# Hybrid network of attention, RWKV, cross-attention, conformer and feed-forward blocks

A Trainium2 kernel in Tile, and a series of changes to it. Each change is traced through the code, then its result is given.

The kernel runs the listed parts in order, with the residual held as eight `[P, S]` tiles `k.x`. Linear layers split each float32 operand into a high and a low `F32R` tile, and TensorE accumulates their products in PSUM. In `first_block`, `token_major` fills `V` and `gate`, `feature_major` fills the query and key tiles, `stick_breaking` uses some of them, and the generator `compress` builds the weights and values of the compressed attention branch in two steps. `qknorm` leaves its second half as a closure in `late`, and the next half of a `feature_major` call or an explicit pop runs it. Tile derives semaphores from the order in which the code records reads and writes, and frees a slot once all accessors of its tile are done.

## The inputs

The reference program's inputs, by name, type and shape:

~~~text
x: float32 [1, 512, 1024]
norm_mix: float32 [1, 1024]
norm_mlp: float32 [1, 1024]
w_in: float32 [1, 1024, 2956]
qk_gain_nsa: float32 [1, 4, 64]
qk_gain_dil: float32 [1, 2, 64]
cmp_pe: float32 [1, 2, 32, 64]
cmp_w1: float32 [1, 2, 2048, 128]
cmp_w2: float32 [1, 2, 128, 64]
w_out: float32 [1, 768, 1024]
w_up: float32 [1, 1024, 4096]
w_down: float32 [1, 4096, 1024]
mem_2: float32 [1, 256, 1024]
mem_norm_g_2: float32 [1024]
norm_mix_g_2: float32 [2, 1024]
norm_xattn_g_2: float32 [2, 1024]
norm_ffn_g_2: float32 [2, 1024]
final_norm_g_2: float32 [1024]
rwkv_mu_2: float32 [1, 6, 1024]
rwkv_w_r_2: float32 [1, 1024, 1024]
rwkv_w_k_2: float32 [1, 1024, 1024]
rwkv_w_v_2: float32 [1, 1024, 1024]
rwkv_w_o_2: float32 [1, 1024, 1024]
rwkv_w0_2: float32 [1, 1024]
rwkv_w1_2: float32 [1, 1024, 64]
rwkv_w2_2: float32 [1, 64, 1024]
rwkv_a0_2: float32 [1, 1024]
rwkv_a1_2: float32 [1, 1024, 64]
rwkv_a2_2: float32 [1, 64, 1024]
rwkv_g1_2: float32 [1, 1024, 160]
rwkv_g2_2: float32 [1, 160, 1024]
rwkv_k_k_2: float32 [1, 1024]
rwkv_k_a_2: float32 [1, 1024]
rwkv_r_k_2: float32 [1, 16, 64]
rwkv_ln_g_2: float32 [1, 1024]
rwkv_ln_b_2: float32 [1, 1024]
rwkv_v0_2: float32 [0, 1024]
rwkv_v1_2: float32 [0, 1024, 32]
rwkv_v2_2: float32 [0, 32, 1024]
conv_w_in_2: float32 [1, 1024, 2048]
conv_b_in_2: float32 [1, 2048]
conv_dw_2: float32 [1, 31, 1024]
conv_dw_b_2: float32 [1, 1024]
conv_ln_g_2: float32 [1, 1024]
conv_ln_b_2: float32 [1, 1024]
conv_w_out_2: float32 [1, 1024, 1024]
conv_b_out_2: float32 [1, 1024]
xattn_w_q_2: float32 [2, 1024, 1024]
xattn_w_kv_2: float32 [2, 1024, 2048]
xattn_w_o_2: float32 [2, 1024, 1024]
ffn_w_in_2: float32 [2, 1024, 5632]
ffn_dw_2: float32 [2, 3, 5632]
ffn_w_out_2: float32 [2, 2816, 1024]
~~~

## The kernel

This version passes the check below. Parts that the changes do not touch are left out, as marked.

~~~python
import numpy as np
from contextlib import ExitStack, contextmanager
from itertools import zip_longest
import concourse.bacc as bacc
import concourse.bass as bass
import concourse.tile as tile
from concourse import mybir
from concourse.bass_utils import run_bass_kernel_spmd
F32 = mybir.dt.float32
F32R = mybir.dt.float32r
BF = mybir.dt.bfloat16
AF = mybir.ActivationFunctionType
ALU = mybir.AluOpType
AX = mybir.AxisListType
PSUM = bass.MemoryType.PSUM
P = 128
S = 512
D = 1024
KT = 8
NEG = -1e30
def fm(v):
    return np.asarray(v).reshape(-1, P).T
def pack(w, nb, kb=8):
    K, N = w.shape
# ... lines 25 to 58 left out
BF_CONSTS = ("m_causal", "m_strict", "m_band", "m4", "m4c", "m16", "m16c") + tuple(f"lv{i}" for i in range(6))
R_CONSTS = ("ident", "negtri", "negone")
def slopes():
    i = np.arange(1, 11, dtype=np.float32)
    return np.exp2(-8.0 * i / 10).astype(np.float32)
# ... lines 64 to 154 left out
class K:
    def __init__(self, ctx, tc, I, at):
        self.tc, self.nc, self.I, self.at = tc, tc.nc, I, at
        nc = self.nc
        e = lambda **k: ctx.enter_context(tc.tile_pool(**k))
        self.pool = lambda s, **k: s.enter_context(tc.tile_pool(reuse_waits="tile", **k))
# ... lines 161 to 163 left out
        self.head = self.cp.tile([P, KT], F32, name="head")
# ... lines 165 to 167 left out
        self.vecs = self.cp.tile([P, nv], F32, name="vecs")
        self.c = {}
        self.epsc = {}
        for i, (key, v) in enumerate(((1e-6, 1e-6), (64e-5, 64e-5), (1e-5, 1e-5), ("lnh", -np.log(2.0)),
                                      ("lnk", 14 * np.log(2.0)))):
            t = self.cp.tile([P, 1], F32, name=f"eps{i}")
# ... lines 174 to 176 left out
    def constants(self, pool, tags):
# ... lines 178 to 181 left out
        call = self.cp.tile([P, nf], F32, name="call")
# ... lines 183 to 188 left out
        ball = self.cp.tile([P, len(BF_CONSTS) * P], BF, name="ball")
        for i, k in enumerate(BF_CONSTS):
            self.c[k] = ball[:, i * P:i * P + P]
        for q in (3, 0, 1, 2):
            raw = pool.tile([P, 4 * P], F32, name=tags[q % 2])
# ... lines 194 to 196 left out
            if q == 3:
                for i, k in enumerate(R_CONSTS):
                    b = self.cp.tile([P, P], F32R, name="r_" + k)
# ... lines 200 to 204 left out
        b = self.cp.tile([P, P], BF, name="b_ident")
# ... lines 206 to 210 left out
    def v(self, name, i=0, rows=slice(0, P)):
        o, n = self.at[name]
        return self.vecs[rows, o + i:o + i + 1]
    def load_x(self):
        self.gain, self.xs = None, []
        self.xs_ = ExitStack()
        xp = self.pool(self.xs_, name="x", bufs=1, side="right")
        self.x = []
        for k in range(KT):
            self.x.append(xp.tile([P, S], F32, name=f"x{k}"))
# ... lines 221 to 225 left out
    def psum(self, s, n, name="mm"):
        self.mm = self.pool(s, name=name, bufs=n, space=PSUM)
    def wpool(self, s, n=2, raw=2, side=None):
        self.wh = self.pool(s, name="wh", bufs=n, side=side)
        self.wr = self.pool(s, name="wr", bufs=raw, side=side)
    @contextmanager
    def queued(self, ins):
        with ExitStack() as s:
            for i in ins:
                s.enter_context(self.tc.issue_after(i.ins))
            yield
    def weights(self, src, n, lo_on=None, cut=1, before=None):
        nc = self.nc
        w = src.shape[-1]
        hi = self.wh.tile([P, w], F32R, name="whi")
        lo = self.wh.tile([P, w], F32R, name="wlo")
        for q in range(cut):
            if before:
                before(q)
            m = slice(q * w // cut, (q + 1) * w // cut)
            raw = self.wr.tile([P, w // cut], F32, name="raw")
            self.last_load = nc.sync.dma_start(raw, src[:, m])
            a = nc.scalar.copy(hi[:, m], raw)
            b = (lo_on or nc.vector).tensor_tensor(lo[:, m], raw, hi[:, m].bitcast(F32), op=ALU.subtract)
        self.last_split = a, b
        return hi.rearrange("p (k n) -> p k n", n=n), lo.rearrange("p (k n) -> p k n", n=n)
    def stacked(self, src, n, rows):
        nc = self.nc
        w = src.shape[-1]
        hi = self.wh.tile([P, w], F32R, name="whi")
        raw = self.wr.tile([P, w], F32, name="raw")
# ... lines 257 to 262 left out
        lo = self.wh.tile([P, w - n], F32R, name="wlo")
        low(lo, slice(0, P), slice(0, w - n))
        return hi, lo
    def split(self, pool, src, tag, gain=None, shape=None, bufs=None):
        nc = self.nc
        hi = pool.tile(shape or [P, S], F32R, name=tag + "h", bufs=bufs)
        lo = pool.tile(shape or [P, S], F32R, name=tag + "l", bufs=bufs)
# ... lines 270 to 281 left out
    def lin_fm(self, w, xs, m, n=P, order=None, nt=S, ps=None):
        if ps is None:
            ps = self.mm.tile([P, S], F32, name="ps")[:, :nt]
        wh, wl = w
        last = len(xs) - 1
        for k, (xh, xl) in enumerate(xs):
            kk = order[k] if order else k
            self.mm3(ps, wh[:, kk, m * P:m * P + n], wl[:, kk, m * P:m * P + n], xh, xl, k == 0, k == last)
        return ps
    def lin_outer(self, ws, xs, order=None):
        pss = [self.mm.tile([P, S], F32, name="ps") for _ in range(2 * len(ws))]
# ... lines 293 to 300 left out
    def lin_tm(self, w, xs, n, outer=False):
        wh, wl = w
        last = len(xs) - 1
        for tiles in [range(4)] if outer else [[i] for i in range(4)]:
            pss = [self.mm.tile([P, S], F32, name="ps")[:, :n] for _ in tiles]
# ... lines 306 to 310 left out
    def rstd_from(self, pool, ps, tag, n=S, eps=1e-6, out=None, scale=1.0, bias="lnh", bufs=1):
        nc = self.nc
        tile = lambda nm: pool.tile([P, n], F32, name=tag + ("_t" if bufs == 2 else nm), bufs=bufs)
# ... lines 314 to 326 left out
    def open_linear(self, pad=0):
        self.lin_ = self.lin_ or ExitStack()
        self.xg = self.pool(self.lin_, name="xg", bufs=1)
        if pad:
            self.xg.tile([P, pad // 4], F32, name="pad")
        if self.ahead:
            self.wr = Turns([self.wr, self.pool(self.lin_, name="wr", bufs=1)])
        else:
            self.wpool(self.lin_)
    def next_norm(self, gain):
        self.gain, self.xs, self.acc = gain, [], None
    def norm_x(self, i, c=slice(0, S)):
        if self.gain:
            self.xs.append(self.split(self.xg, self.x[i], f"xg{i}", gain=self.v(self.gain, i)))
        q = self.xg.tile([P, S], F32, name="rms_t", bufs=2) if i else self.st.tile([P, S], F32, name="rms")
# ... lines 342 to 353 left out
    def squares(self, pool=None, tag="rms_t"):
        return pool or self.xg, self.acc, ("", tag)
    def rms(self, tiles, pool):
        return self.rms_end(self.rms_begin(tiles, pool))
    def rms_begin(self, tiles, pool, tags=("rms_a", "rms_t"), eng=None):
        nc = self.nc
        acc = None
        for k, x in enumerate(tiles):
            q = pool.tile([P, S], F32, name=tags[k > 0], bufs=2 if k else 1)
# ... lines 363 to 368 left out
    def rms_end(self, sums):
        pool, acc, tags = sums
        self.rstd = out = self.st.tile([P, S], F32, name="rms")
        ps = self.mm.tile([P, S], F32, name="ps")
# ... lines 373 to 376 left out
    def __init__(self, t):
        self.t, self.at, self.n = t, {}, 0
    def tile(self, shape, dt=F32, name=None, bufs=1):
        if name not in self.at:
            self.at[name] = self.n
            self.n += shape[1]
        return self.t[:shape[0], self.at[name]:self.at[name] + shape[1]]
class Turns:
    def __init__(self, pools):
        self.pools, self.n = pools, {}
    def tile(self, shape, dt, name):
        i = self.n[name] = self.n.get(name, -1) + 1
        return self.pools[i % len(self.pools)].tile(shape, dt, name=name)
def first_block(ctx, k):
# ... lines 391 to 397 left out
    V = keep.tile([P, 4, 896], F32, name="V")
    qa = keep.tile([66, 10, S], F32, name="qa")
    ka = keep.tile([66, 8, S], F32, name="ka")
    kc = keep.tile([66, 32], F32, name="kc")
    gate = keep.tile([P, 4, 12], F32, name="gate")
    rcol = keep.tile([P, 8], F32, name="rcol")
    gcm = keep.tile([P, 4, 4], F32, name="gcm")
    gcv = gate.rearrange("p i (h b) -> p i h b", b=3)
    sq = [keep.tile([P, S], F32, name=f"sq{i}") for i in range(3)]
    sk = [keep.tile([P, S], F32, name=f"sk{i}") for i in range(3)]
    stk = [keep.tile([P, S], F32, name=f"stk{i}") for i in range(2)]
# ... lines 409 to 414 left out
    def finish(o, i):
        ys[i] = k.split(yp, o, f"y{i}")
    def stick_breaking(pr):
        ap = sbp
        o = op.tile([P, S], F32, name="o")
        for h in range(2):
            r = hs[h]
            vcol = slice((2 * pr + h) * 64, (2 * pr + h) * 64 + 64)
            spl = []
            for j in (3, 2, 1, 0):
                n = S - P * j
                z = sp.tile([P, S], F32, name="s")
                nc.tensor.matmul(z[:, :n], sk[pr][r, j * P:j * P + P], sq[pr][r, j * P:], start=True, stop=False)
                nc.tensor.matmul(z[:, :P], c["b_ident"], c["m_strict"], start=False, stop=True)
                t = ap.tile([P, S], F32, name="sb_t")
                nc.scalar.activation(t[:, :n], z[:, :n], AF.Abs)
                nc.scalar.activation(t[:, :n], t[:, :n], AF.Exp, scale=-1.0)
                nc.scalar.activation(t[:, :n], t[:, :n], AF.Ln, bias=1.0)
                g = t[:, :n] if n > P else ap.tile([P, n], F32, name=f"sb_g{j}")
                nc.vector.scalar_tensor_tensor(g, z[:, :n], 0.0, t[:, :n], op0=ALU.max, op1=ALU.add)
                gh = None
                if n > P:
                    g, gh = k.split(ap, g, f"sb_{j}", shape=[P, n])[::-1]
                spl.append((j, g, gh))
                for jj, gg, ggh in spl:
                    m = S - P * jj
                    off = n - m
                    wt = "negtri" if jj == j else "negone"
                    last = jj == j
                    if m > P:
                        nc.tensor.matmul(z[:, off:n], c["r_" + wt], gg, start=False, stop=False, skip_group_check=True)
                        nc.tensor.matmul(z[:, off:n], c["r_" + wt], ggh, start=False, stop=last, skip_group_check=True)
                    else:
                        nc.tensor.matmul(z[:, off:n], c[wt], gg, start=False, stop=last, skip_group_check=True)
                a = ap.tile([P, S], F32, name="sb_a")
                nc.scalar.activation(a[:, :n], z[:, :n], AF.Exp)
                nc.tensor.matmul(o[r, j * P:], V[:, j, vcol], a[:, :n], start=(j == 3), stop=(j == 0), skip_group_check=True)
        t = ap.tile([P, S], F32, name="sb_a")
        nc.scalar.copy(t, o)
        nc.sync.dma_start(ysc[pr], t)
    with ExitStack() as s1:
# ... lines 456 to 473 left out
        def qknorm(ps, gains, outs, scale=1.0):
            raw = xp.tile([P, S], F32, name="rms_t", bufs=2)
            nc.vector.tensor_tensor(raw, ps, k.rstd, op=ALU.mult)
            s = tp.tile([P, S], F32, name="sq_qk", bufs=1)
            nc.scalar.activation(s, raw, AF.Square)
            def rest():
                ms = k.mm.tile([P, S], F32, name="ps")
# ... lines 481 to 487 left out
        gq = keep.tile([P, 2], F32, name="gq")
        nc.vector.tensor_scalar(gq[:, 0:1], k.v("gn0"), 0.125, None, op0=ALU.mult)
        nc.vector.tensor_scalar(gq[:, 1:2], k.v("gd0"), 0.125, None, op0=ALU.mult)
        def token_major(b, w=None):
            n = 256 if b < 3 else 140
            m = min(n, 896 - b * 256)
            w = w or k.weights(k.I["w_in_tm"][b] if b < 3 else k.I["w_in_tl"], n, cut=2)
            for i, ps in enumerate(k.lin_tm(w, xs, n, outer=b == 0)):
                if b + i == 0:
                    k.rms_end(sums)
                    psc = k.mm.tile([P, S], F32, name="ps")
                    for j in range(4):
                        nc.tensor.transpose(psc[:, j * P:j * P + P], k.rstd[:, j * P:j * P + P], c["ident"])
                    nc.vector.tensor_copy(rcol[:, :4], psc.rearrange("p (i q) -> p i q", q=P)[:, :, 0])
                nc.scalar.activation(V[:, i, b * 256:b * 256 + m], ps[:, :m], AF.Copy, scale=rcol[:, i:i + 1])
                if b == 3:
                    nc.scalar.activation(gate[:, i], ps[:, 128:140], AF.Copy, scale=rcol[:, i:i + 1])
            if b == 3:
                k.tables(nc.scalar.activation(gate, gate, AF.Sigmoid))
        def feature_major(b, w=None):
            rstd = k.rstd
            w = w or k.weights(k.I["w_in_fm"][b], 256, cut=2)
            for m in range(2):
                f = 2 * b + m
                ps = k.lin_fm(w, xs, m)
                while late:
                    late.pop()()
                if f < 6 and m == 0:
                    nc.vector.scalar_tensor_tensor(sq[b], ps, 0.125, rstd, op0=ALU.mult, op1=ALU.mult)
                elif f < 6:
                    nc.vector.tensor_tensor(sk[b], ps, rstd, op=ALU.mult)
                elif f < 8:
                    h = (f - 6) * 2
                    qknorm(ps, [gq[r, 0:1] for r in hs], [qa[0:64, h], qa[0:64, h + 1]])
                elif f == 8:
                    for j in range(2):
                        r = hs[j]
                        nc.vector.tensor_tensor(stk[j][0:64], ps[r], rstd[r], op=ALU.mult)
                        nc.gpsimd.tensor_copy(stk[j][64:128, 0:S - 1], stk[j][0:64, 1:S])
                elif f == 9:
                    qknorm(ps, [k.v("gn2", 0, hs[0]), k.v("gn3", 0, hs[1])], [ka[0:64, 0], ka[0:64, 1]])
                elif f < 13:
                    h = 4 + (f - 10) * 2
                    qknorm(ps, [gq[r, 1:2] for r in hs], [qa[0:64, h], qa[0:64, h + 1]])
                else:
                    h = 2 + (f - 13) * 2
                    qknorm(ps, [k.v("gd1", 0, r) for r in hs], [ka[0:64, h], ka[0:64, h + 1]])
        def room(name):
            return yp.tile([P, S], F32R, name=name).bitcast(F32)
        def compress():
            cut = Cut(room("y2h"))
            w2 = room("y2l")[:, :128].rearrange("p (a b) -> p a b", b=64)
            nc.sync.dma_start(w2.rearrange("p a b -> p (a b)"), k.I["cmp_w2"])
            ps = op.tile([P, S], F32, name="o")
            for j in range(2):
                rhs = room("y0h").rearrange("p (l n) -> p l n", n=32)
                o0, _ = k.at[f"pe{j}"]
                src = bass.AP(tensor=stk[j].tensor, offset=stk[j].offset, ap=[list(stk[j].ap[0]), [2, 16], [16, 31]])
                nc.vector.tensor_tensor(rhs[:, :, :31], src,
                                        k.vecs[:, o0:o0 + 16].unsqueeze(2).to_broadcast([P, 16, 31]), op=ALU.add)
                for l in range(16):
                    if l % 4 == 0:
                        w1 = room(("y0l", "y1h", "y1l")[l // 4 % 3]).rearrange("p (b c) -> p b c", c=P)
                        nc.sync.dma_start(w1.rearrange("p b c -> p (b c)"),
                                          k.I["cmp_w1"][:, (j * 16 + l) * P:(j * 16 + l + 4) * P])
                    nc.tensor.matmul(ps[:, 32 * j:32 * j + 31], w1[:, l % 4], rhs[:, l, :31], start=(l == 0), stop=(l == 15))
            hid = cut.tile([P, 64], name="hid").rearrange("p (j n) -> p j n", n=32)
            k.tables(nc.scalar.activation(hid[:, :, :31], ps[:, :64].rearrange("p (j n) -> p j n", n=32)[:, :, :31],
                                          AF.Gelu_apprx_tanh))
            ps = op.tile([P, S], F32, name="o")
            nc.tensor.matmul(ps[:64, :31], w2[:, 0], hid[:, 0, :31], start=True, stop=True)
            nc.tensor.matmul(ps[:31, 64:128], hid[:, 1, :31], w2[:, 1], start=True, stop=True)
            kraw = cut.tile([64, 31], name="kraw")
            nc.scalar.copy(kraw, ps[:64, :31])
            ksq = cut.tile([64, 31], name="ksq")
            nc.scalar.activation(ksq, ps[:64, :31], AF.Square)
            vc = cut.tile([31, 64], name="vc")
            nc.scalar.copy(vc, ps[:31, 64:128])
            ps = op.tile([P, S], F32, name="o")
            nc.tensor.matmul(ps[:, :31], c["blk64"][0:64, :], ksq, start=True, stop=True)
            y = k.rstd_from(cut, ps[:, :31], "ckn", 31)
            nc.vector.scalar_tensor_tensor(kc[0:64, :31], kraw, k.v("gn1", 0, hs[0]), y[0:64],
                                           op0=ALU.mult, op1=ALU.mult)
            yield
            for i in range(4):
                nc.vector.tensor_scalar(gcm[:, i], gcv[:, i, :, 0], c["has_cmp"][:, i:i + 1], None, op0=ALU.mult)
            ps = op.tile([P, S], F32, name="o")
            pv = ps.rearrange("p (h i n) -> p h i n", h=4, i=4)
            for h in range(4):
                for i in range(4):
                    nc.tensor.matmul(pv[:, h, i, :31], qa[:, h, i * P:i * P + P], kc[:, :31], start=True, stop=True)
            s3 = keep.tile([P, S], F32, name="stk0").rearrange("p (a n) -> p a n", n=32)
            sc = s3.rearrange("p (h i) n -> p h i n", h=4)
            mc = c["m_cmp"].rearrange("p (i n) -> p i n", n=32)
            for h in range(4):
                nc.vector.tensor_tensor(sc[:, h, :, :31], pv[:, h, :, :31], mc[:, :, :31], op=ALU.add)
            cm = cut.tile([P, 16], name="cm")
            nc.vector.tensor_reduce(cm, s3[:, :, :31], axis=AX.X, op=ALU.max)
            nc.vector.tensor_tensor(s3[:, :, :31], s3[:, :, :31], cm.unsqueeze(2).to_broadcast([P, 16, 31]), op=ALU.subtract)
            nc.scalar.activation(s3[:, :, :31], s3[:, :, :31], AF.Exp)
            cl = cut.tile([P, 16], name="cl")
            nc.vector.tensor_reduce(cl, s3[:, :, :31], axis=AX.X, op=ALU.add)
            nc.vector.reciprocal(cl, cl)
            nc.vector.tensor_tensor(cl.rearrange("p (h i) -> p h i", h=4), cl.rearrange("p (h i) -> p h i", h=4),
                                    gcm.rearrange("p i h -> p h i"), op=ALU.mult)
            nc.vector.tensor_tensor(s3[:, :, :31], s3[:, :, :31], cl.unsqueeze(2).to_broadcast([P, 16, 31]), op=ALU.mult)
            yield sc, vc
        token_major(0, w)
        feature_major(0, wf)
        sps.close()
        op = e(s0, name="fb_o", bufs=1, space=PSUM)
        sp = e(s0, name="fb_s", bufs=3, space=PSUM)
        k.psum(sps, 4)
        stick_breaking(0)
        token_major(1)
        feature_major(1)
        mem = mem_begin(k, mp, xp, tp, rcol[:, 4:6])
        feature_major(2)
        stick_breaking(1)
        stick_breaking(2)
        feature_major(4)
        token_major(3)
        feature_major(3)
        comp = compress()
        next(comp)
        token_major(2)
        while late:
            late.pop()()
        sc, vc = next(comp)
        for b in range(5, 8):
            feature_major(b)
# ... lines 619 to 622 left out
    def pair(srcs, dsts, o, vs, start, stop):
        for src, dst, copy in zip(srcs, dsts, (nc.scalar.copy, nc.vector.tensor_copy)):
            last = copy(dst, src)
        for h in range(2):
            i = nc.tensor.matmul(o[hs[h]], vs[h], dsts[h], start=start, stop=stop, skip_group_check=True)
            if h == 0:
                tc.add_manual_dep(i.ins, last.ins.name, mybir.DependencyInfo(
                    mybir.DependencyClass.Sync, mybir.DependencyReason.DATA), reason="both heads")
    def transpose_pv(probs, o, vsl, starts, stop):
        js = sorted({j for _, j in probs[0]}, reverse=True)
        for j in js:
# ... lines 634 to 636 left out
            for h in range(2):
                pt = sp.tile([P, S], F32, name="s")
# ... lines 639 to 641 left out
                dst.append(ap.tile([P, S], F32, name="pts", bufs=4)[:, :n * P])
            pair(pts, dst, o[:, lo * P:(lo + n) * P], [V[:, j, v] for v in vsl],
                 starts and j == js[0], stop and j == js[-1])
    for pr in range(2):
        o = op.tile([P, S], F32, name="o")
        pts, dst = [], []
        for hh in range(2):
            pt = sp.tile([P, S], F32, name="s")
# ... lines 650 to 652 left out
            dst.append(ap.tile([P, S], F32, name="p3", bufs=4)[:31])
        pair(pts, dst, o, [vc, vc], True, True)
        for br in range(2):
            probs = [{}, {}]
            for hh in range(2):
                h = 2 * pr + hh
                nm = ap.tile([P, 4], F32, name="nm", bufs=4)
                l = ap.tile([P, 4], F32, name="l", bufs=4)
                p = [ap.tile([P, (i + 1) * P], F32, name=f"p{i}", bufs=4) for i in range(4)]
                for i in range(4):
                    n = (i + 1) * P
                    z = sp.tile([P, S], F32, name="s")
# ... lines 665 to 677 left out
    o = op.tile([P, S], F32, name="o")
    mk = [("m_causal", "m_band"), ("m4c", "m4"), ("m16c", "m16")]
    pr_ = [[{}, {}] for _ in range(3)]
    for hh in range(2):
        for i in range(4):
            zs = []
            nm = ap.tile([P, 4], F32, name="nm", bufs=4)
            l = ap.tile([P, 4], F32, name="l", bufs=4)
            for g in range(3):
# ... lines 687 to 689 left out
                z = sp.tile([P, S], F32, name="s")
# ... lines 691 to 699 left out
            for g in range(3):
                z, lo, nb = zs[g]
                p = ap.tile([P, nb * P], F32, name=f"p{i}" if g else f"d{i}", bufs=4 if g else 2)
# ... lines 703 to 725 left out
    for i in range(3):
        t = yr.tile([P, S], F32, name="yt", bufs=2)
        nc.sync.dma_start(t, ysc[i])
        ys[3 + i] = k.split(yr, t, f"y{i}")
    for m in range(KT):
        w = k.weights(k.I["w_out"][m], P)
        ps = k.lin_fm(w, [ys[i] for i in (3, 4, 5, 0, 1)], 0, ps=fl.tile([P, S], F32, name="fl"))
# ... lines 733 to 772 left out
def mlp(k):
    nc, tc = k.nc, k.tc
    with ExitStack() as s1:
# ... lines 776 to 778 left out
        for ch in range(4):
            hid = []
            for b in range(4):
# ... lines 782 to 785 left out
                for m, ps in enumerate(pss):
                    t = tp.tile([P, S], F32, name="ht")
# ... lines 788 to 792 left out
def mem_begin(k, xp, qp, tp, rcol):
    nc, xs, acc = k.nc, [], None
    for i in range(KT):
        t = xp.tile([P, 256], F32, name="mem", bufs=2)
        nc.sync.dma_start(t, k.I["mem"][i])
        xs.append(k.split(xp, t, f"mg{i}", gain=k.v("mem_norm", i), shape=[P, 256]))
        q = qp.tile([P, S], F32, name="rms_t", bufs=2)[:, :256]
        nc.scalar.activation(q, t, AF.Square)
        if acc is not None:
            nc.vector.tensor_tensor(q, acc, q, op=ALU.add)
        acc = q
    ps = k.mm.tile([P, S], F32, name="ps")
    nc.tensor.matmul(ps[:, :256], k.c["ones_d"], acc, start=True, stop=True)
    rstd = k.rstd_from(tp, ps[:, :256], "qkn", 256, out=xp.tile([P, 256], F32, name="mem", bufs=2))
    psc = k.mm.tile([P, S], F32, name="ps")
    for i in range(2):
        nc.tensor.transpose(psc[:, i * P:i * P + P], rstd[:, i * P:i * P + P], k.c["ident"])
    nc.vector.tensor_copy(rcol, psc.rearrange("p (i q) -> p i q", q=P)[:, :2, 0])
    return xs, rstd, rcol
def mem_kv(k, xp, mm, xs, rstd, rcol):
    nc, tc = k.nc, k.tc
    KB = 2
    k.kmem = tc.dram_tile([2, KT, P, 256], F32, name="kmem")
    k.vmem = tc.dram_tile([2, 2, P, D], F32, name="vmem")
    for l in range(2):
        for b in range(8):
            pss = [mm.tile([P, S], F32, name="fl")[:, :256] for _ in range(2)]
# ... lines 820 to 830 left out
            for j, ps in enumerate(pss):
                t = xp.tile([P, 256], F32, name="kvt")
# ... lines 833 to 838 left out
def xattn(k, l):
    nc, tc, c = k.nc, k.tc, k.c
    with ExitStack() as s1:
        op = k.pool(s1, name="xa_o", bufs=1)
        os = []
        with ExitStack() as s2:
# ... lines 845 to 850 left out
            def query(h):
                w = k.ahead.pop(0) if k.ahead else k.weights(k.I[f"xq{l}"][h], 256)
                bank = (lambda: sp.tile([P, S], F32, name="xpt", tag="xpt", bufs=2)) if h == 1 else lambda: None
                return [k.lin_fm(w, xs, m, ps=bank()) for m in range(2)]
            def scaled(pss):
                q = []
                for m, ps in enumerate(pss):
                    t = k.xg.tile([P, S], F32, name="rms_t", bufs=2)
# ... lines 859 to 861 left out
            def memory():
                km, vh, vl = [], kvp.tile([P, 2, D], F32R, name="vmh"), kvp.tile([P, 2, D], F32R, name="vml")
                for i in range(KT):
                    t = lp.tile([P, 256], F32, name="xkm")
                    nc.sync.dma_start(t, k.kmem[l, i])
                    km.append(k.split(kvp, t, f"km{i}", shape=[P, 256]))
                for j in range(2):
                    for d in range(4):
                        cs = slice(d * 256, d * 256 + 256)
                        t = lp.tile([P, 256], F32, name="xkm")
# ... lines 872 to 881 left out
            for h in range(4):
# ... lines 883 to 885 left out
                nm = qp.tile([P, 8], F32, name="xnm")
                l_ = nm[:, 4:]
                pt = [sp.tile([P, S], F32, name="xpt", tag="xpt", bufs=2) for _ in range(2)]
                for i in range(4):
                    z = sp.tile([P, 256], F32, name="xz", tag="xz", bufs=2)
# ... lines 891 to 895 left out
                    p = qp.tile([P, 256], F32, name="xp")
# ... lines 897 to 902 left out
                for d in range(2):
                    o = sp.tile([P, S], F32, name="xo", tag="xo", bufs=1)
# ... lines 905 to 910 left out
def ffn(k, l):
    nc, tc = k.nc, k.tc
    with ExitStack() as s1:
        k.psum(s1, 8)
        hp = k.pool(s1, name="ff_h", bufs=1)
        tp = k.pool(s1, name="ff_t", bufs=2)
        xs, sums = k.normed(f"norm_ffn{l}")
        us = [[tp.tile([P, S + 2], F32, name=f"u{m}_{i}", bufs=1) for i in range(2)] for m in range(2)]
        for m in range(2):
            for i in range(2):
                nc.vector.memset(us[m][i][:, 0:2], 0.0)
        f = 0
        for nk in (8, 8, 6):
            hid = []
            for i in range(nk):
                w = k.weights(k.I[f"ffn_in{l}"][f], 256)
                cv = []
                pss = [k.lin_fm(w, xs, m) for m in range(2)]
                if f == 0:
                    rstd = k.rms_end(sums)
                for m, ps in enumerate(pss):
                    u = us[m][f % 2]
                    d = lambda j: k.v(f"ffn_dw{l}", f * 6 + m * 3 + j)
                    nc.vector.tensor_tensor(u[:, 2:], ps, rstd, op=ALU.mult)
                    t = tp.tile([P, S], F32, name=f"cv{m}")
                    nc.scalar.activation(t, u[:, 2:], AF.Copy, scale=d(2))
                    nc.vector.scalar_tensor_tensor(t, u[:, 1:S + 1], d(1), t, op0=ALU.mult, op1=ALU.add)
                    nc.vector.scalar_tensor_tensor(t, u[:, 0:S], d(0), t, op0=ALU.mult, op1=ALU.add)
                    cv.append(t)
                act = nc.scalar.activation(cv[0], cv[0], AF.Silu)
                if f == 21:
                    k.tables(act)
                nc.vector.tensor_tensor(cv[1], cv[0], cv[1], op=ALU.mult)
                hid.append(k.split(hp, cv[1], f"hid{i}"))
                f += 1
            if nk == 8:
                residual(k, k.I[f"ffn_out{l}"][(f // 8 - 1) * 4:(f // 8) * 4], hid, outer=True)
            else:
                residual(k, k.I[f"ffn_outt{l}"], hid, outer=True, gain="" if l else "norm_mix1", halves=l)
def conformer(k):
    nc, tc, c = k.nc, k.tc, k.c
    W, PE_TAPS, POOL_TAPS = 31, (5,) * 5 + (6, 9, 16), (6,) * 6 + (5, 0)
    with ExitStack() as s1:
# ... lines 954 to 957 left out
        conv = [cp.tile([P, S], F32, name=f"conv{m}") for m in range(KT)]
        mean = cp.tile([P, S], F32, name="mean")
        sums = [stp.tile([P, S], F32, name=f"sum{i}") for i in range(2)]
        with ExitStack() as s2:
# ... lines 962 to 964 left out
            ub = [tp.tile([P, S + W - 1], F32, name=f"ub{i}", bufs=1) for i in range(3)]
# ... lines 966 to 976 left out
            def gated(m, ps, psv):
                sg = tp.tile([P, S], F32, name="sg_t")
# ... lines 979 to 982 left out
                t = tp.tile([P, S], F32, name="t1")
# ... lines 984 to 986 left out
                ps = k.mm.tile([P, S], F32, name="ps")
                n = PE_TAPS[m]
                for j in range(n):
                    dg = tp.tile([P, P], F32, name="dg", bufs=6)
# ... lines 991 to 995 left out
            def convolved(m, u, ps):
                o = conv[m]
                n = PE_TAPS[m]
                o2 = tp.tile([P, S], F32, name="conv2")
# ... lines 1000 to 1004 left out
                for j in range(W - POOL_TAPS[m], W):
                    t = tp.tile([P, S], F32, name="ct" if o3 else "conv3")
# ... lines 1007 to 1021 left out
            def summed(m):
                o = conv[m]
                if m == 0:
                    ps = k.mm.tile([P, S], F32, name="ps")
# ... lines 1026 to 1028 left out
                q = tp.tile([P, S], F32, name="csq")
# ... lines 1030 to 1044 left out
        var = tp.tile([P, S], F32, name="var")
# ... lines 1046 to 1052 left out
        for m in range(KT):
            t = tp.tile([P, S], F32, name="cy", bufs=3)
# ... lines 1055 to 1061 left out
def final(k, out):
    nc = k.nc
    with ExitStack() as s1:
# ... lines 1065 to 1067 left out
        fo = tp.tile([P, KT, S], F32, name="fo")
        rstd = k.st.tile([P, S], F32, name="rms")
        for i in (3, 4, 5):
            nc.scalar.activation(k.x[i], k.x[i], AF.Copy, scale=k.v("final_norm", i))
        for h, c in enumerate(HALVES):
            ps = k.mm.tile([P, S], F32, name="ps")[:, :S // 2]
# ... lines 1074 to 1085 left out
HALVES = (slice(0, S // 2), slice(S // 2, S))
NCH = 8
DEC = float(np.exp(-0.5))
def rwkv(k):
# ... lines 1090 to 1092 left out
    with ExitStack() as s1:
        k.psum(s1, 6)
        hp = k.pool(s1, name="rk_h", bufs=1)
        h = [hp.tile([P, S + 1], F32, name=f"h{m}") for m in range(KT)]
        omu = hp.tile([P, 48], F32, name="omu")
        o0, _ = k.at["mu0"]
        nc.vector.tensor_scalar(omu, k.vecs[:, o0:o0 + 48], -1.0, 1.0, op0=ALU.mult, op1=ALU.add)
        scm = hp.tile([P, NCH, 64], F32, name="scm")
        hp.tile([P, 400], F32, name="pad")
# ... lines 1102 to 1107 left out
        wa.tile([P, 1024], F32, name="pad")
# ... lines 1109 to 1120 left out
        def mix(i, pool, first=False):
            out, last = [], []
            for m in range(KT):
                t = tp.tile([P, S], F32, name="mx")
# ... lines 1125 to 1134 left out
        def stored(j, m, t):
            nc.sync.dma_start(scr[m, :, j], t)
        def big(i, nm, j, pool, first=()):
# ... lines 1138 to 1146 left out
            for b in range(4):
                w = third if b == 2 and third else k.weights(k.I[nm][b], 256) if 2 * b >= len(pss) else None
                for m in range(2):
                    ps = k.lin_fm(w, xs, m) if w else pss[2 * b + m]
                    t = ev.tile([P, S], F32, name="ev")
# ... lines 1152 to 1154 left out
        def lora(j, pool):
# ... lines 1156 to 1160 left out
            la = tp.tile([P, S], F32, name="la", bufs=1)
            lh = tp.tile([P, S], F32R, name="lah", bufs=1)
            ll = tp.tile([P, S], F32R, name="lal", bufs=1)
# ... lines 1164 to 1166 left out
            for m in range(KT):
                ps = k.mm.tile([P, S], F32, name="ps")
# ... lines 1169 to 1171 left out
                t = ev.tile([P, S], F32, name="ev")
                if j == 0:
                    sg = tp.tile([P, S], F32, name="sg_t")
# ... lines 1175 to 1181 left out
        def gates(pool):
# ... lines 1183 to 1186 left out
            t = tp.tile([P, S], F32, name="sg_t")
            nc.scalar.activation(t, ps, AF.Sigmoid)
            gh, gl = k.split(tp, t, "la", bufs=1)
            ps = k.lin_fm(w, xs, 1, 96, ps=k.mm.tile([P, S], F32, name="ps")[:96])
            t = tp.tile([P, S], F32, name="sg_t")[:96]
            nc.scalar.activation(t, ps, AF.Sigmoid)
            yield
            g3 = tp.tile([P, S], F32R, name="la", bufs=1)[:96]
            nc.scalar.copy(g3, t)
            nc.vector.tensor_tensor(g3[64:], t[64:], g3[64:].bitcast(F32), op=ALU.subtract)
            for m in range(KT):
                ps = k.mm.tile([P, S], F32, name="ps")
# ... lines 1199 to 1201 left out
                t = ev.tile([P, S], F32, name="ev")
# ... lines 1203 to 1218 left out
        k.wh, k.wr = vh, vr
        half = lambda b, q: k.weights(k.I["r_w_v"][b][:, q * D:q * D + D], 256)
        ahead = [half(0, q) for q in range(2)]
        done(l1)
    def values(psum):
        for b in range(4):
            pss = [psum() for _ in range(2)]
            for q in range(2):
                wh, wl = ahead.pop(0) if ahead else half(b, q)
                for m, ps in enumerate(pss):
                    for kk in range(4):
                        ms = slice(m * P, m * P + P)
                        xh, xl = xs[4 * q + kk]
                        k.mm3(ps, wh[:, kk, ms], wl[:, kk, ms], xh, xl, q + kk == 0, q == 1 and kk == 3)
                    if q == 0:
                        yield
            for m, ps in enumerate(pss):
                t = vp.tile([P, S], F32, name="ev")
                (nc.scalar.copy if m else nc.vector.tensor_copy)(t, ps)
                nc.sync.dma_start(scr[2 * b + m, :, 4], t)
                yield
    rwkv_core(k, scr, values, vs, xsp)
def rwkv_core(k, scr, filler, vstack, xsp):
# ... lines 1242 to 1246 left out
    with ExitStack() as s1, ExitStack() as s2:
# ... lines 1248 to 1256 left out
        NZ = 4
        N_ = [cp.tile([P, 4, P], F32, name=f"N{i}") for i in range(NZ)]
        for n in N_:
            nc.vector.tensor_copy(n, c["ident"].unsqueeze(1).to_broadcast([P, 4, P]))
        Z_ = [[cp.tile([P, 4, P], BF, name=f"Z{l}_{i}") for l in range(5)] for i in range(2)]
        for i in range(2):
            for l in range(5):
                nc.gpsimd.tensor_copy(Z_[i][l], c["b_ident"].unsqueeze(1).to_broadcast([P, 4, P]))
        mrw = c["m_rw"]
        bid = c["b_ident"]
        ide = c["ident"]
        two_i = c["two_i"].unsqueeze(1).to_broadcast([P, 4, P])
        one_i = ide.unsqueeze(1).to_broadcast([P, 4, P])
        e1s = [cp.tile([P, NCH, 65], F32, name=f"e1_{i}") for i in range(2)]
        for e in e1s:
            nc.gpsimd.memset(e[:, :, 0:1], 1.0)
        def prep(p, PL):
            eng = nc.gpsimd if p > 1 else nc.vector
            pg = pp.tile([P, 4, S], F32, name="pg")
            nc.sync.dma_start(pg, scr[p, :, 0:4])
# ... lines 1277 to 1281 left out
            AR = pp.tile([P, NCH, 2, 64], F32, name="AR", bufs=2)
            BK = pp.tile([P, NCH, 2, 64], F32, name="BK", bufs=2)
            eng.tensor_tensor(AR[:, :, 1], v3(rv), e1[:, :, 1:], op=ALU.mult)
            kk = ep.tile([P, S], F32, name="kk")
            nc.scalar.activation(kk, kv, AF.Copy, scale=k.v("r_k_k", p))
            sq = ep.tile([P, S], F32, name="q0")
            nc.scalar.activation(sq, kk, AF.Square)
            ps = mm.tile([P, S], F32, name="ps")
# ... lines 1290 to 1297 left out
            t = ep.tile([P, S], F32, name="q0")
# ... lines 1299 to 1301 left out
            t = ep.tile([P, S], F32, name="q1")
# ... lines 1303 to 1305 left out
            bo = pp.tile([P, S], F32, name="bo")
            nc.vector.scalar_tensor_tensor(bo, rv, k.v("r_r_k", p), t, op0=ALU.mult, op1=ALU.mult)
            for j in range(2):
                nc.gpsimd.tensor_copy(PL[:, j, p % 2], e1[hs[j], :, 64])
            pl = hA.tile([P, NCH], F32, name="pl", bufs=4)
            nc.gpsimd.tensor_copy(pl, e1[:, :, 64])
# ... lines 1312 to 1314 left out
        def value(p, bo):
            if p not in loaded:
                vv = loaded[p] = pp.tile([P, S], F32, name="vv", bufs=4)
                nc.sync.dma_start(vv, scr[p, :, 4])
                ps = mm.tile([P, S], F32, name="ps")
# ... lines 1320 to 1325 left out
        def held(i):
            return later["h"] if i else hA
        def unit(g, ops, pr):
            hf = par = g % 2
            p, AR, BK, bo, pl = ops
            N, Z = N_[count[0] % NZ], Z_[count[0] % 2]
            count[0] += 1
            ME = held(g % 3).tile([P, 2, 4, P], F32, name="ME")
            RB = held(g % 3).tile([64, 2, 4, 64], F32, name="RB")
            def psum():
                return pt.tile([P, 4, P], F32, name=f"pt{par}")
# ... lines 1337 to 1349 left out
            Nb = tp.tile([P, 4, P], BF, name=f"Nb{par}")
# ... lines 1351 to 1354 left out
            BT = held(g % 3).tile([P, 4, P], F32, name="BT")
# ... lines 1356 to 1370 left out
            def keep(o, dt=F32R):
                t = tp.tile([P, 4, P], dt, name=("qr" if dt != BF else "qb") + str(par), bufs=4)
# ... lines 1373 to 1375 left out
            for l in range(5):
# ... lines 1377 to 1380 left out
                if l == 0:
                    T = Z[0]
                else:
                    T = keep(prod(Tt, Z[l]), F32R if l == 4 else BF)
# ... lines 1385 to 1389 left out
            Z5 = tp.tile([P, 4, P], F32R, name=f"qr{par}", bufs=4)
            nc.vector.tensor_tensor(Z5, two_i, z, op=ALU.subtract)
            yield
            T = keep(prod(Tt, Z5))
# ... lines 1394 to 1396 left out
            E = tp.tile([P, 4, P], F32R, name=f"qr{par}", bufs=4)
            nc.vector.tensor_tensor(E, one_i, z, op=ALU.subtract)
            yield
            UV, XV = values(g)
# ... lines 1401 to 1410 left out
            T2t = held(g % 2).tile([P, 4, P], F32, name="T2t", bufs=2)
# ... lines 1412 to 1423 left out
        def chain(hf, us, UV, XV, XN, PL, yps):
            nonlocal SP
            for u in range(4):
                ch = 4 * hf + u
                pb = pc.tile([P, 8, 64], F32, name="pc")
# ... lines 1429 to 1432 left out
                G = hA.tile([P, 2, 64], F32, name="G")
# ... lines 1434 to 1440 left out
                if dst is not None:
# ... lines 1442 to 1448 left out
                    if ch < NCH - 2:
                        SP = hA.tile([64, 2, 2, 64], F32, name="SP")
                        sp_eng.tensor_tensor(SP, dst, PL[:, :, :, ch + 1].unsqueeze(3).to_broadcast([64, 2, 2, 64]), op=ALU.mult)
                for pr in range(2):
                    ME, RB, _, _ = us[pr]
# ... lines 1454 to 1458 left out
        def post(p, yps):
            qp, psum = later["q"], lambda: mm.tile([P, S], F32, name="ps")
            if p == KT - 1:
                qp, psum = tail["pool"], lambda: py.tile([P, S], F32, name="y")
            bg = qp.tile([P, 2, S], F32, name="bg")
            nc.sync.dma_start(bg, scr[p, :, 4:6])
            bo, gt = bg[:, 0], bg[:, 1]
            y = qp.tile([P, S], F32, name="y", bufs=2 if p < KT - 1 else 1)
# ... lines 1467 to 1472 left out
            q = qp.tile([P, S], F32, name="q")
# ... lines 1474 to 1480 left out
            nc.vector.scalar_tensor_tensor(y, y, k.v("r_ln_b", p), bo, op0=ALU.add, op1=ALU.add)
            (nc.gpsimd if p < 6 else nc.vector).tensor_tensor(y, gt, y, op=ALU.mult)
            if p < 6:
                nc.sync.dma_start(zscr[p], y)
# ... lines 1485 to 1487 left out
        SP = None
        tail = {}
        vs = {}
        def values(g):
            if g not in vs:
                vs[g] = [held(g % 2).tile([P, 4, 2, 2, 64], F32, name=nm, bufs=1) for nm in ("UV", "XV")]
            return vs[g]
        def output_begin(s):
            k.wpool(s, raw=1)
            zp = k.pool(s, name="rk_z", bufs=1)
            tail["pool"] = zp
            tail["part"] = part = []
            zs = []
            for m in range(6):
                z = zp.tile([P, S], F32, name="z", bufs=2)
                nc.sync.dma_start(z, zscr[m])
                zs.append(k.split(zp, z, f"zs{m}"))
            for b in range(4):
                wh, wl = k.weights(k.I["r_w_o"][b], 256)
                if b == 3:
                    tail["w"] = k.weights(k.I["r_w_ot"], D)
                for m in range(2):
                    ps = pt.tile([P, 4, P], F32, name=f"pt{m}").rearrange("p a b -> p (a b)")
                    o = zp.tile([P, S], F32, name=f"part{2 * b + m}")
                    nc.sync.dma_start(o, xsp[2 * b + m])
                    for i, (xh, xl) in enumerate(zs):
                        ms = slice(m * P, m * P + P)
                        k.mm3(ps, wh[:, i, ms], wl[:, i, ms], xh, xl, i == 0, i == 5)
# ... lines 1516 to 1518 left out
        def output_end():
# ... lines 1520 to 1522 left out
            k.lin_ = ExitStack()
            k.wpool(k.lin_, raw=1, side="right")
            with k.queued([k.last_load]):
                k.ahead = [k.weights(k.I["xq0"][h], 256, lo_on=e) for h, e in enumerate((nc.vector, nc.gpsimd))]
            for m in range(KT):
                ps = k.lin_fm(w, zs, m, ps=pt.tile([P, 4, P], F32, name=f"pt{m % 2}").rearrange("p a b -> p (a b)"))
                nc.vector.tensor_tensor(k.x[m], ps, part[m], op=ALU.add)
        PRI, STEPS, EARLY = 50, 24, 2
        TAIL, NQ = (1, 6), 0
        quads, running, ready, side = {}, [], {}, []
        def advance(n=1):
            for _ in range(n):
# ... lines 1535 to 1541 left out
        def aside(n=1):
            for _ in range(n):
                if side:
                    try:
                        next(side[0])
                    except StopIteration:
                        side.pop(0)
        def behind(i, gen, n):
            with k.queued(i):
                for _ in range(n):
                    next(gen, None)
        def operands(q):
            PL = hA.tile([64, 2, 2, NCH], F32, name="PL")
# ... lines 1555 to 1558 left out
        def begin(g):
            while g // 2 not in quads:
                aside()
            running.append((g, units(*[(g, quads[g // 2][1][i], i) for i in range(2)])))
            if g % 2 and g < KT - 1:
                side.append(operands(g // 2 + 1))
        side.append(operands(0))
        begin(0)
        for _ in filler(lambda: py.tile([P, S], F32, name="y")):
            if len(running):
                advance()
        vstack.close()
        later["h"] = k.pool(vstack, name="rc_hb", bufs=4, side="right")
        later["q"] = k.pool(vstack, name="rc_q", bufs=1, side="right")
        begin(1)
        for g in range(KT):
            q, hf = g // 2, g % 2
            while g not in ready:
                advance()
            if g + 2 < KT:
                begin(g + 2)
            if g == KT - 1:
                while side:
                    aside()
                s2.close()
                out = output_begin(s2)
                next(out)
            if hf == 0:
                nc.vector.memset(vs[g][1][0:64, 0], 0.0)
                yps = [py.tile([P, S], F32, name="y") for _ in range(2)]
                while g + 1 not in vs:
                    advance()
            n = 0
            hops = chain(hf, ready[g], *vs[g], vs[g + 1][1] if hf == 0 else None, quads[q][0], yps)
            while True:
                with tc.high_priority(PRI):
                    i = next(hops, None)
                if i is None:
                    break
                n += 1
                with k.queued(i[:NQ]):
                    advance(STEPS * n // 12 - STEPS * (n - 1) // 12)
                    aside()
                if g == KT - 1:
                    behind(i[:1], out, TAIL[0])
            if hf == 1:
                for i in range(2):
                    side.append(post(2 * q + i, yps[i]))
                    next(side[-1])
        for pair in zip_longest(*side):
            for i in pair:
                if i is not None:
                    behind(i, out, TAIL[1])
        for _ in out:
# ... lines 1613 to 1615 left out
def build(tc, I, O, at, parts=("first", "rwkv", "x0", "f0", "conf", "x1", "f1", "final")):
    with ExitStack() as ctx:
# ... lines 1618 to 1621 left out
        if "first" not in parts:
            with tc.tile_pool(name="ctmp", bufs=1) as tp, tc.tile_pool(name="cps", bufs=1, space=PSUM) as k.mm:
# ... lines 1624 to 1628 left out
        for p in parts:
            if p[0] == "x" and (k.ahead or not k.lin_):
                k.open_linear()
            steps[p]()
        if k.lin_:
            k.lin_.close()
        if "final" not in parts:
            for i in range(KT):
                tc.nc.sync.dma_start(O["out"][i], k.x[i])
        k.xs_.close()
def kernel(**inputs):
    arrays, at = host(inputs)
    nc = bacc.Bacc("TRN2", target_bir_lowering=False, num_devices=1)
    I = {n: nc.dram_tensor(n, a.shape, F32, kind="ExternalInput").ap() for n, a in arrays.items()}
    O = {"out": nc.dram_tensor("out", (KT, P, S), F32, kind="ExternalOutput").ap()}
    with tile.TileContext(nc, schedule_with_timeline_sim=True) as tc:
        build(tc, I, O, at)
    r = run_bass_kernel_spmd(nc, [arrays], core_ids=[0])
    return np.ascontiguousarray(np.asarray(r.results[0]["out"]).reshape(D, S).T[None])
~~~

## The check

Each version is built for the chip and then run in the instruction-level simulator with its race detector on. The run must end, and the outputs must be finite and agree with the reference within bounds. A version can fail by a data race (a PSUM bank conflict among them), a semaphore race, a deadlock, NaN or inf, wrong values, a read of memory that it has not written, or a refusal by the build. The simulator fills memory that was never written with NaN and refuses most reads of bytes that still belong to an earlier tile. Tile gives a tile its slot at its first write; tiles of one tag take their slots in the order in which the code first writes them, while other ready work may be reordered; a deadlock over slots is found when the kernel is built.

## Change 1, to the kernel above

~~~diff
--- before.py
+++ after.py
@@ -536,6 +536,8 @@
             return yp.tile([P, S], F32R, name=name).bitcast(F32)
         def compress():
             cut = Cut(room("y2h"))
+            for i in range(4):
+                nc.vector.tensor_scalar(gcm[:, i], gcv[:, i, :, 0], c["has_cmp"][:, i:i + 1], None, op0=ALU.mult)
             w2 = room("y2l")[:, :128].rearrange("p (a b) -> p a b", b=64)
             nc.sync.dma_start(w2.rearrange("p a b -> p (a b)"), k.I["cmp_w2"])
             ps = op.tile([P, S], F32, name="o")
@@ -569,8 +571,6 @@
             nc.vector.scalar_tensor_tensor(kc[0:64, :31], kraw, k.v("gn1", 0, hs[0]), y[0:64],
                                            op0=ALU.mult, op1=ALU.mult)
             yield
-            for i in range(4):
-                nc.vector.tensor_scalar(gcm[:, i], gcv[:, i, :, 0], c["has_cmp"][:, i:i + 1], None, op0=ALU.mult)
             ps = op.tile([P, S], F32, name="o")
             pv = ps.rearrange("p (h i n) -> p h i n", h=4, i=4)
             for h in range(4):
@@ -601,21 +601,22 @@
         stick_breaking(0)
         token_major(1)
         feature_major(1)
-        mem = mem_begin(k, mp, xp, tp, rcol[:, 4:6])
         feature_major(2)
         stick_breaking(1)
         stick_breaking(2)
+        mem = mem_begin(k, mp, xp, tp, rcol[:, 4:6])
+        token_major(2)
         feature_major(4)
+        feature_major(3)
         token_major(3)
-        feature_major(3)
         comp = compress()
         next(comp)
-        token_major(2)
         while late:
             late.pop()()
         sc, vc = next(comp)
-        for b in range(5, 8):
-            feature_major(b)
+        feature_major(5)
+        feature_major(6)
+        feature_major(7)
         late.pop()()
     sps.close()
     fl = e(s0, name="fb_fl", bufs=4, space=PSUM)
~~~

The change moves the `gcm` products to the start of `compress`, runs `mem_begin` after `stick_breaking(2)`, and reorders the calls so that `token_major(2)` and `feature_major(3)` precede `token_major(3)`. Two things are to be checked: whether `gate` is completely written before `compress` first reads it through `gcv`, and whether the `rest` pending from `feature_major(3)` keeps its `rms_t` and `sq_qk` tiles intact until popped.

`token_major(3)` copies `ps[:, 128:140]` into `gate[:, i]` for four values of `i`. Four slices of 12 columns are the whole `[P, 4, 12]` tile, and the Sigmoid then rewrites it in place. This call stands directly before `comp = compress()`, and the `gcm` loop runs inside `next(comp)`. The ScalarE writes are already in the access history when VectorE's reads of `gcv[:, i, :, 0]` are traced, so Tile makes those reads wait and all of `gate` is written.

`feature_major(3)` covers f = 6 and 7. Each half runs `while late:` before its `qknorm`, so only the `rest` of f = 7 remains, holding one of two `rms_t` slots and the single `sq_qk` slot. Then `token_major(3)` fills weight tiles, PSUM, `V` and `gate`, and `compress` fills `yp`, `op`, `cut`, `gcm` and `kc`. The pop follows, ahead of `feature_major(5)`. `mem_begin`, which also takes `rms_t`, runs earlier, after f = 4 and 5 took the `sq`/`sk` branches. Both tiles stay intact, and the pop precedes the reads of `qa[:, h, ...]`.

Verdict: it passes the check.

Result: the version passed the check.

## Change 2, to the kernel above

This one passes the check and is taken as given; a later change starts from it.

~~~diff
--- before.py
+++ after.py
@@ -1261,7 +1261,7 @@
         Z_ = [[cp.tile([P, 4, P], BF, name=f"Z{l}_{i}") for l in range(5)] for i in range(2)]
         for i in range(2):
             for l in range(5):
-                nc.gpsimd.tensor_copy(Z_[i][l], c["b_ident"].unsqueeze(1).to_broadcast([P, 4, P]))
+                nc.scalar.copy(Z_[i][l], c["b_ident"].unsqueeze(1).to_broadcast([P, 4, P]))
         mrw = c["m_rw"]
         bid = c["b_ident"]
         ide = c["ident"]
@@ -1520,10 +1520,6 @@
             zs, part, w = [tail[6], tail[7]], tail["part"], tail["w"]
             vstack.close()
             k.load_x()
-            k.lin_ = ExitStack()
-            k.wpool(k.lin_, raw=1, side="right")
-            with k.queued([k.last_load]):
-                k.ahead = [k.weights(k.I["xq0"][h], 256, lo_on=e) for h, e in enumerate((nc.vector, nc.gpsimd))]
             for m in range(KT):
                 ps = k.lin_fm(w, zs, m, ps=pt.tile([P, 4, P], F32, name=f"pt{m % 2}").rearrange("p a b -> p (a b)"))
                 nc.vector.tensor_tensor(k.x[m], ps, part[m], op=ALU.add)
@@ -1619,6 +1615,7 @@
         steps = {"first": lambda: first_block(ctx, k), "rwkv": lambda: rwkv(k), "x0": lambda: xattn(k, 0),
                  "f0": lambda: ffn(k, 0), "conf": lambda: conformer(k), "x1": lambda: xattn(k, 1),
                  "f1": lambda: ffn(k, 1), "final": lambda: final(k, O["out"])}
+        k.lin_ = None
         if "first" not in parts:
             with tc.tile_pool(name="ctmp", bufs=1) as tp, tc.tile_pool(name="cps", bufs=1, space=PSUM) as k.mm:
                 k.load_x()
@@ -1627,7 +1624,7 @@
                     tc.nc.sync.dma_start(k.x[i], I["x"][i])
                 k.rms(k.x, tp)
         for p in parts:
-            if p[0] == "x" and (k.ahead or not k.lin_):
+            if p[0] == "x" and not k.lin_:
                 k.open_linear()
             steps[p]()
         if k.lin_:
~~~

## Change 3, on top of change 2

~~~diff
--- before.py
+++ after.py
@@ -536,6 +536,8 @@
             return yp.tile([P, S], F32R, name=name).bitcast(F32)
         def compress():
             cut = Cut(room("y2h"))
+            for i in range(4):
+                nc.vector.tensor_scalar(gcm[:, i], gcv[:, i, :, 0], c["has_cmp"][:, i:i + 1], None, op0=ALU.mult)
             w2 = room("y2l")[:, :128].rearrange("p (a b) -> p a b", b=64)
             nc.sync.dma_start(w2.rearrange("p a b -> p (a b)"), k.I["cmp_w2"])
             ps = op.tile([P, S], F32, name="o")
@@ -569,8 +571,6 @@
             nc.vector.scalar_tensor_tensor(kc[0:64, :31], kraw, k.v("gn1", 0, hs[0]), y[0:64],
                                            op0=ALU.mult, op1=ALU.mult)
             yield
-            for i in range(4):
-                nc.vector.tensor_scalar(gcm[:, i], gcv[:, i, :, 0], c["has_cmp"][:, i:i + 1], None, op0=ALU.mult)
             ps = op.tile([P, S], F32, name="o")
             pv = ps.rearrange("p (h i n) -> p h i n", h=4, i=4)
             for h in range(4):
@@ -601,21 +601,22 @@
         stick_breaking(0)
         token_major(1)
         feature_major(1)
-        mem = mem_begin(k, mp, xp, tp, rcol[:, 4:6])
         feature_major(2)
         stick_breaking(1)
         stick_breaking(2)
+        mem = mem_begin(k, mp, xp, tp, rcol[:, 4:6])
         feature_major(4)
+        feature_major(3)
         token_major(3)
-        feature_major(3)
         comp = compress()
         next(comp)
         token_major(2)
         while late:
             late.pop()()
         sc, vc = next(comp)
-        for b in range(5, 8):
-            feature_major(b)
+        feature_major(5)
+        feature_major(6)
+        feature_major(7)
         late.pop()()
     sps.close()
     fl = e(s0, name="fb_fl", bufs=4, space=PSUM)
~~~

The change computes `gcm` at the start of `compress`, runs `mem_begin` after `stick_breaking(2)`, swaps `feature_major(3)` with `token_major(3)`, and unrolls the last loop. Two things are to be checked: whether the `rest` left by `feature_major(3)` finds its `rms_t` and `sq_qk` tiles intact when popped, and whether `token_major(3)` has written all of `gate` before `gcm` is computed from `gcv`.

`feature_major(4)` ends with the `rest` of f = 9 pending. `feature_major(3)` pops it after its first `lin_fm`, pops that of f = 6 after its second, and leaves f = 7. With one closure open at a time, the `bufs=1` tile `sq_qk` and the two `rms_t` slots suffice. Before the pop, `token_major(3)` and `token_major(2)` write weight tiles, PSUM, `gate` and `V` columns 768 to 895 and 512 to 767, while `compress` writes `yp`, `op`, `cut`, `gcm` and `kc`. `mem_begin` takes `rms_t` before `feature_major(4)`, when f = 0 to 5 have gone through the `f < 6` branches. The closure finds its inputs intact, and it runs before the second `next(comp)` reads `qa` heads 0 to 3.

`gate` receives four 12-column copies and the Sigmoid within `token_major(3)`, one line above `comp = compress()`. The `gcm` loop executes in the first `next(comp)` and reads columns 0, 3, 6 and 9 of each slice. Those VectorE reads are traced after the ScalarE writes, so each has a write to wait for. Unrolling `range(5, 8)` keeps the calls 5, 6, 7.

Verdict: it passes the check.

Result: the version passed the check.

## Change 4, on top of change 1

~~~diff
--- before.py
+++ after.py
@@ -536,8 +536,6 @@
             return yp.tile([P, S], F32R, name=name).bitcast(F32)
         def compress():
             cut = Cut(room("y2h"))
-            for i in range(4):
-                nc.vector.tensor_scalar(gcm[:, i], gcv[:, i, :, 0], c["has_cmp"][:, i:i + 1], None, op0=ALU.mult)
             w2 = room("y2l")[:, :128].rearrange("p (a b) -> p a b", b=64)
             nc.sync.dma_start(w2.rearrange("p a b -> p (a b)"), k.I["cmp_w2"])
             ps = op.tile([P, S], F32, name="o")
@@ -571,6 +569,8 @@
             nc.vector.scalar_tensor_tensor(kc[0:64, :31], kraw, k.v("gn1", 0, hs[0]), y[0:64],
                                            op0=ALU.mult, op1=ALU.mult)
             yield
+            for i in range(4):
+                nc.vector.tensor_scalar(gcm[:, i], gcv[:, i, :, 0], c["has_cmp"][:, i:i + 1], None, op0=ALU.mult)
             ps = op.tile([P, S], F32, name="o")
             pv = ps.rearrange("p (h i n) -> p h i n", h=4, i=4)
             for h in range(4):
@@ -601,16 +601,17 @@
         stick_breaking(0)
         token_major(1)
         feature_major(1)
+        mem = mem_begin(k, mp, xp, tp, rcol[:, 4:6])
         feature_major(2)
         stick_breaking(1)
         stick_breaking(2)
         mem = mem_begin(k, mp, xp, tp, rcol[:, 4:6])
-        token_major(2)
         feature_major(4)
         feature_major(3)
-        token_major(3)
         comp = compress()
         next(comp)
+        token_major(3)
+        token_major(2)
         while late:
             late.pop()()
         sc, vc = next(comp)
~~~

The change returns the `gcm` products to after the first `yield` of `compress`, adds an earlier `mem_begin` call beside the existing one, and issues `token_major(3)` and `token_major(2)` after `next(comp)`. Two things are to be checked: whether the first call's `mg` and `mem` tiles are released before the second call writes those tags, and whether `gate` is written before `compress` resumes and reads it.

Each `mem_begin` call takes nine tiles of tag `mem`, eight loads and the `rstd` output, on two slots, and one high and one low `mg` tile per `i`. In the first call a load is read by `k.split` and the Square, and `rstd` by two transposes, all traced before the call returns. The name `mem` is then rebound, leaving the first call's `mg` tiles with the accesses of their `k.split`. Tile frees a slot after its tile's accessors. The second call's first load, tenth of its tag, can take the slot of the eighth, whose readers wait for nothing in the second call. So the slots come free without a circle, and both calls give `rcol[:, 4:6]` the same values.

The first `next(comp)` stops at the `yield` after `kc`, having worked on `stk`, `hid`, `kraw`, `ksq` and `vc`. `token_major(3)` next writes four 12-column slices of `gate` and the Sigmoid. The second `next(comp)` then traces the `gcm` loop, so VectorE's reads of `gcv` wait for those ScalarE writes. The late closure of f = 7 is popped first, completing `qa` heads 0 to 3.

Verdict: it passes the check.

Result: the version passed the check.

## Change 5, on top of change 1

~~~diff
--- before.py
+++ after.py
@@ -536,8 +536,6 @@
             return yp.tile([P, S], F32R, name=name).bitcast(F32)
         def compress():
             cut = Cut(room("y2h"))
-            for i in range(4):
-                nc.vector.tensor_scalar(gcm[:, i], gcv[:, i, :, 0], c["has_cmp"][:, i:i + 1], None, op0=ALU.mult)
             w2 = room("y2l")[:, :128].rearrange("p (a b) -> p a b", b=64)
             nc.sync.dma_start(w2.rearrange("p a b -> p (a b)"), k.I["cmp_w2"])
             ps = op.tile([P, S], F32, name="o")
@@ -571,6 +569,8 @@
             nc.vector.scalar_tensor_tensor(kc[0:64, :31], kraw, k.v("gn1", 0, hs[0]), y[0:64],
                                            op0=ALU.mult, op1=ALU.mult)
             yield
+            for i in range(4):
+                nc.vector.tensor_scalar(gcm[:, i], gcv[:, i, :, 0], c["has_cmp"][:, i:i + 1], None, op0=ALU.mult)
             ps = op.tile([P, S], F32, name="o")
             pv = ps.rearrange("p (h i n) -> p h i n", h=4, i=4)
             for h in range(4):
@@ -601,16 +601,17 @@
         stick_breaking(0)
         token_major(1)
         feature_major(1)
+        mem = mem_begin(k, mp, xp, tp, rcol[:, 4:6])
         feature_major(2)
         stick_breaking(1)
         stick_breaking(2)
-        mem = mem_begin(k, mp, xp, tp, rcol[:, 4:6])
-        token_major(2)
         feature_major(4)
         feature_major(3)
-        token_major(3)
         comp = compress()
         next(comp)
+        token_major(2)
+        token_major(3)
+        feature_major(5)
         while late:
             late.pop()()
         sc, vc = next(comp)
~~~

The change returns the `gcm` products to after the first `yield`, moves `mem_begin` back before `feature_major(2)`, and issues `token_major(2)`, `token_major(3)` and an extra `feature_major(5)` after `next(comp)`. Two things are to be checked: whether `gate` is written before the resumed `compress` reads it through `gcv`, and whether the repeated `feature_major(5)` leaves `qa` correct and its tiles free to be reused.

The first `next(comp)` runs to the `yield` behind the `kc` product. After it, `token_major(3)` traces four copies of `ps[:, 128:140]` into `gate[:, i]`, 48 columns in all, and the Sigmoid. The `gcm` loop now lies beyond that `yield`, so `sc, vc = next(comp)` traces it after these writes. Tile gives VectorE's reads of `gcv[:, i, :, 0]` a wait on ScalarE, and `gate` is complete.

`feature_major(5)` covers f = 10 and 11, writing `qa` heads 4 to 7. In the added call the first half pops the `rest` of f = 7, the second pops f = 10, and the `while late:` below pops f = 11. The later call starts with `late` empty and leaves f = 11, which `feature_major(6)` pops before its own `qknorm`. One closure is open at a time, so one `sq_qk` slot and two `rms_t` slots are enough. Both calls use the same weights, `xs`, `gq` and `k.rstd`, so the rewrite stores equal values. The resumed `compress` reads heads 0 to 3, completed by then.

Verdict: it passes the check.

Result: the version passed the check.
